# A change to a kernel

A Trainium2 kernel in raw Bass. Each change is traced through the code before it is run; then its result is given, and at the end why.

## The inputs

From the reference program:

~~~python
D_MODEL = 1024
BATCH = 1
SEQ = 256
DEPTH = 2
N_A_LAYERS = DEPTH // 2
N_B_LAYERS = DEPTH - N_A_LAYERS
N_META = 16
EPS = 1e-6
NEG_INF = -1e30
D_FF = 2816
GLA_HEADS = 4
GLA_DK = D_MODEL // 2 // GLA_HEADS
GLA_DV = D_MODEL // GLA_HEADS
GLA_QK = GLA_HEADS * GLA_DK
GLA_V = GLA_HEADS * GLA_DV
GLA_RANK = 16
GLA_TAU = 16.0
GLA_IN = 2 * GLA_QK + 2 * GLA_V + GLA_RANK
CHUNK = 64
N_Q_HEADS = 16
N_KV_HEADS = 4
HEAD_DIM = 64
GROUP = N_Q_HEADS // N_KV_HEADS
WINDOW = 128
ROT_DIM = HEAD_DIM // 4
ROPE_THETA = 500000.0
DEPTH_2 = 1
HG_HEADS = 4
HG_DK = 128
HG_DV = 128
HG_KEY_WIDTH = HG_HEADS * HG_DK
HG_WIDTH = HG_HEADS * HG_DV
HG_CHUNK = 64
MB_HEADS = 8
MB_DH = 64
MB_WIDTH = MB_HEADS * MB_DH
MB_BLOCK = 256
MB_TOPK = 3
MB_QCHUNK = 16
REL_BUCKETS = 32
REL_MAX_DIST = 128
N_GROUPS = 4
EXPERTS_PER_GROUP = 8
N_EXPERTS = N_GROUPS * EXPERTS_PER_GROUP
TOP_K = 2
EXPERT_HIDDEN = 512
MOE_BLOCK = 128
DN_ALPHA = (2.0 * DEPTH_2) ** 0.25
DN_BETA = (8.0 * DEPTH_2) ** -0.25
def setup_inputs(seed=0):
    out = dict(first_inputs(seed))
    for name, value in second_inputs(seed + 1).items():
        if name != "x":
            out[name + "_2"] = value
    return out
def setup_inputs(seed=0):
    import zlib
    import numpy as np
    out = dict(_drawn_inputs(seed))
    spreads = {}
    factors = {'gla_norm': 2.706,
     'kv_norm': 3.182,
     'swa_sinks': 8.0,
     'b_in_2': 8.0,
     'lb_logits_2': 7.995,
     'hg_norm_g_2': 3.565,
     'rel_bias_2': 3.22,
     'b_group_2': 38.335,
     'b_expert_2': 24.197,
     'ln2_b_2': 2.809}
    for name, (base, spread) in spreads.items():
        noise = np.random.default_rng([zlib.crc32(name.encode()), seed]).standard_normal(out[name].shape)
        drawn = base * np.exp(spread * noise) if base else spread * noise
        out[name] = __import__('jax').numpy.asarray(drawn.astype(out[name].dtype))
    for name, factor in factors.items():
        out[name] = (out[name] * factor).astype(out[name].dtype)
    return out
~~~

## The kernel

This version passes the check below. Parts that the changes do not touch are left out, as marked.

~~~python
from contextlib import ExitStack
import numpy as np
import concourse.bass as bass
from concourse import mybir
F32 = mybir.dt.float32
F32R = mybir.dt.float32r
I32 = mybir.dt.int32
U32 = mybir.dt.uint32
ALU = mybir.AluOpType
ACT = mybir.ActivationFunctionType
AX = mybir.AxisListType.X
P = 128
D = 1024
KT = D // P
SEQ = 256
# ... lines 16 to 18 left out
FT = FF // P
EPS = 1e-6
LN_EPS = 1e-5
GH, GDK, GDV, CH = 4, 128, 256, 64
RANK = 16
NEG = -1e30
ALPHA = float(2.0 ** 0.25)
# ... lines 26 to 31 stand in the diff
RAW = 2
PARTS = 4
UNIT = 2 * KT * P
OUT_UNIT = FT * P
HALF = OUT_UNIT // 2
EXP_UNITS = 3
PIECE = 2 * UNIT
C_COLS = {}
for _name, _n in (("ident", P), ("ones", P), ("rot", P), ("pairmask", P), ("upper", P), ("iota", 2 * SLOTS),
                  ("reset_g", TA), ("reset_h", SEQ), ("cos", TA), ("sin", TA),
                  ("swa0", P + META), ("swa1", SEQ + META), ("ninf", SEQ), ("onehot", 384)):
    C_COLS[_name] = (sum(n for _, n in C_COLS.values()), _n)
NC_COLS = sum(n for _, n in C_COLS.values())
LEVELS = [64, 32, 16, 8, 4, 2, 1, 0]
P_COLS = {}
for _name, _n in (("gains", 96), ("kv_norm", KT), ("b_gate", GH), ("gla_norm", 2), ("w_lr", KT * RANK),
# ... lines 48 to 51 left out
def constants():
# ... lines 53 to 57 left out
    part = np.where(d < 8, i + 8, i - 8)
    m = i[d < 16]
    c["rot"][part[m], m] = 1
    s, t = i[:, None], i[None, :]
    c["pairmask"][:] = (s // CH == t // CH) & (s <= t)
    c["upper"][:] = s < t
    c["iota"][:] = np.arange(2 * SLOTS)
    col = np.arange(TA)
    c["reset_g"][:] = col % CH != 0
    c["reset_h"][:] = np.arange(SEQ) % P != 0
    inv = np.float32(500000.0) ** (-np.arange(0, 16, 2, dtype=np.float32) / np.float32(16))
    pos = np.where(col < SEQ, col + META, col - SEQ).astype(np.float32)
    ang = pos[None, :] * inv[d % 8][:, None]
# ... lines 71 to 98 left out
        self.banks, self.base = banks, {b: uses[b] for b in banks}
        for i in range(n):
            uses[banks[i % len(banks)]] += 1
    def at(self, i, it=0, body=0):
        b = self.banks[i % len(self.banks)]
        return b, self.base[b] + i // len(self.banks) + it * (body // len(self.banks))
def two_blocks(nc, xT, w_units, w_out_units, w_gate_up, w_down, table, levels, params, rows, out):
    ctx = ExitStack()
    with ctx:
        def sb(name, shape, dt=F32):
            return ctx.enter_context(nc.sbuf_tensor(name, shape, dt))
        def sem(name):
            return ctx.enter_context(nc.semaphore(name))
        h = sb("h", [P, KT * TA])
        x_hi = sb("x_hi", [P, KT * TA], F32R)
        x_lo = sb("x_lo", [P, KT * TA], F32R)
# ... lines 115 to 119 left out
        rs = sb("rs", [P, TA])
        kT = sb("kT", [P, 2, TA])
        vs = sb("vs", [P, 3, 256])
        small = sb("small", [P, 320])
        cst = sb("cst", [P, NC_COLS])
# ... lines 125 to 129 left out
        with before_moe as early:
# ... lines 131 to 134 left out
            w_lo = eb("w_lo", [P, PARTS * HALF], F32R)
            with ExitStack() as ffn_only:
                hid_hi = ffn_only.enter_context(nc.sbuf_tensor("hid_hi", [P, FT * TA], F32R))
# ... lines 138 to 144 stand in the diff
        bias_rows = nc.dram_tensor("bias_rows", [8, P * 384], F32, kind="Internal").ap()
        def C(name, a=0, b=None, parts=slice(0, P)):
            at, n = C_COLS[name]
            return cst[parts, at + a:at + (n if b is None else b)]
# ... lines 149 to 154 left out
        place = [0]
# ... lines 156 to 161 left out
        R_SUM, R_BIAS, LN_STATS, LN_MV = slice(110, 146), slice(146, 182), 184, 208
        LN_RS, LN_STD, LN_NEG, LN_SHIFT = slice(212, 214), slice(214, 216), slice(216, 218), slice(218, 220)
        m_lg, m_lb = zg[:, 0:D], zg[:, D:2 * D]
# ... lines 165 to 194 left out
        place[0] = 0
# ... lines 196 to 200 left out
        place[0] = 0
# ... lines 202 to 216 left out
        place[0] = 0
        def moe_room(n):
            at = place[0]
# ... lines 220 to 227 stand in the diff
                        ("o2", 64), ("gtop", 2), ("top1", 2), ("top2", 2), ("place", 2), ("ev", 2), ("pg", 2),
                        ("w1", 2), ("w2", 2), ("dest", 4), ("cnt", 32), ("nb", 32), ("end", 32), ("beg", 32),
                        ("eb", MAXB), ("cmp", MAXB * 32)):
# ... lines 231 to 246 stand in the diff
        consts_in, params_in, x_in, levels_in, rows_in, ln2_in = (
            sem(n) for n in ("consts_in", "params_in", "x_in", "levels_in", "rows_in", "ln2_in"))
        bias_out, bias_in, out_stored = sem("bias_out"), sem("bias_in"), sem("out_stored")
        full = [sem(f"full{b}") for b in range(8)]
        evac = [sem(f"evac{b}") for b in range(8)]
        landed = [sem(f"landed{s}") for s in range(RAW)]
        hi_made, lo_made, hw_made = sem("hi_made"), sem("lo_made"), sem("hw_made")
        e_landed = [sem(f"e_landed{s}") for s in range(2 * EXP_UNITS)]
        half_begun = sem("half_begun")
        exp_begun = sem("exp_begun")
        ht_made, w_taken, yhi_made = sem("ht_made"), sem("w_taken"), sem("yhi_made")
        sq_made, sq_used, std_made = sem("sq_made"), sem("sq_used"), sem("std_made")
        squared, sums_made = sem("squared"), sem("sums_made")
        eps_set, eps_made, turned_back = sem("eps_set"), sem("eps_made"), sem("turned_back")
        xhi_made, scaled = sem("xhi_made"), sem("scaled")
        gate_silu, hid_made = sem("gate_silu"), sem("hid_made")
        x_ready, h_ready = sem("x_ready"), sem("h_ready")
        act_chain, dve_chain = sem("act_chain"), sem("dve_chain")
        soft_made, decay_in, decay_made = (sem(n) for n in ("soft_made", "decay_in", "decay_made"))
        q_roped, neg_max, exp_made, p_ready = (sem(n) for n in ("q_roped", "neg_max", "exp_made", "p_ready"))
        lb_in, lb_exp = sem("lb_in"), sem("lb_exp")
        hg_arg, hg_ln, lvl_in, lvl_exp, lvl_ready = (
            sem(n) for n in ("hg_arg", "hg_ln", "lvl_in", "lvl_exp", "lvl_ready"))
        ln1_out, ln1_in, ln1_cols, stats_made, ln_std, x_scale, x2_gained, x2_ready = (
# ... lines 271 to 276 stand in the diff
        fin_centred, fin_squared, fin_var, fin_std, out_ready = (
            sem(n) for n in ("fin_centred", "fin_squared", "fin_var", "fin_std", "out_ready"))
# ... lines 279 to 281 left out
        plan = {}
# ... lines 283 to 285 left out
        def tiles(name, banks, n):
            plan[name] = Tiles(uses, banks, n)
        tiles("stat0", [7], 1)
        tiles("rconst", [6], 1)
        tiles("bias", [4, 5], 8)
# ... lines 291 to 342 left out
        tiles("route", [3], 1)
        tiles("xtok", [4, 5, 6, 7], 4)
# ... lines 345 to 353 stand in the diff
            return min([v[0] for v in plan.values() if isinstance(v, tuple) and v[0] > first] + [N_UNITS]) - first
        keys = [key for key, val in plan.items() if isinstance(val, tuple)]
# ... lines 356 to 363 left out
        for key in keys:
            kind, row, first, n = int(key.startswith("out")), rows_at[key], plan[key][0], n_units_of(key)
            last = runs[-1] if runs else None
# ... lines 367 to 371 left out
        for kind, _, first, n in runs:
# ... lines 373 to 381 left out
        def _(sp):
# ... lines 383 to 402 left out
            def load_expert(e, slot, wait=None, of=range(EXP_UNITS)):
                for i in of:
                    if wait is not None:
                        sp.wait_ge(exp_begun, wait + i)
                    src = w_gate_up[bass.ds(e, 1), 4 * P * i:4 * P * (i + 1), :] if i < 2 else w_down[bass.ds(e, 1), :, :]
                    at = slot * EXP_UNITS + i
                    sp.dma_start(ring[:, at * PIECE:(at + 1) * PIECE],
                                 src.rearrange("a (p k) n -> p (a k n)", k=4)).then_inc(e_landed[at], 16)
            sp.wait_ge(x_ready, 12 * KT)
            load_expert(1, 1, of=(2,))
            sp.wait_ge(lo_made, 2 * N_UNITS)
            load_expert(0, 0, of=(0,))
            t = plan["wo"][1].at(7)
            sp.wait_ge(full[t[0]], t[1] + 1)
# ... lines 417 to 423 stand in the diff
                    load_expert(e, j, 2 * EXP_UNITS * pair + EXP_UNITS * (j - 2) + 2)
        @block.gpsimd
        def _(pool):
            for i in (6, 7):
                pool.wait_ge(evac[plan["bias"].at(i)[0]], plan["bias"].at(i)[1] + 1)
# ... lines 429 to 438 left out
            for i in range(2):
                with nc.allow_non_contiguous_dma(reason="gains in the order of the gathered tiles"):
                    pool.dma_start(small[:, 272 + 8 * i:280 + 8 * i].rearrange("p (a k) -> p a k", k=4),
                                   ln1_rows[0, i * D:(i + 1) * D].rearrange("(a f k) -> f a k", a=2, k=4)).then_inc(ln1_cols, 16)
# ... lines 443 to 450 left out
            pool.dma_start(zg[:, 0:2 * D], ln1_rows.to_broadcast([P, 2 * D])).then_inc(ln1_in, 16)
            t = plan["wo"][1].at(7)
            pool.wait_ge(full[t[0]], t[1] + 1)
            pool.dma_start(m_g, rows[:, 1024:2048]).then_inc(ln2_in, 16)
# ... lines 455 to 466 stand in the diff
        def _(pe):
            def mm(out_ap, lhsT, rhs, start, stop):
                return nc.tensor.matmul(out_ap, lhsT, rhs, start=start, stop=stop, skip_group_check=True)
            def turn(out_ap, in_ap):
                k = in_ap.shape[0]
                return nc.tensor.transpose(out_ap, in_ap, C("ident", 0, k, slice(0, k)))
            def free(t):
                if not isinstance(t[1], int) or t[1] > 0:
                    pe.wait_ge(evac[t[0]], t[1])
                return ps[t[0]]
            def taken(t):
                pe.wait_ge(evac[t[0]], t[1] + 1)
# ... lines 479 to 553 left out
                    m = mm(bank[:, 0:w], C("ones"), tile(zg, i, w), i == 0, i == 1)
# ... lines 555 to 560 left out
            X, HID = (x_hi, x_lo), (hid_hi, hid_lo)
# ... lines 562 to 676 left out
                mm(bank[:, 0:TA], C("ones"), tile(g_sq, 2 * i, TA), True, False)
                mm(bank[:, 0:TA], C("ones"), tile(g_sq, 2 * i + 1, TA), False, True).then_inc(full[t[0]], 1)
# ... lines 679 to 692 left out
                mm(bank[:, 0:TA], C("rot"), tile(s_kraw, i, TA), True, True).then_inc(full[t[0]], 1)
# ... lines 694 to 842 left out
            t_route = plan["route"].at(0)
            def tokens(m):
                taken(T.at(m))
                x_tiles = [plan["xtok"].at(2 * p + m // 4) for p in range(2)]
# ... lines 847 to 859 left out
                if m == KT - 1:
                    r.then_inc(full[t_route[0]], 1)
# ... lines 862 to 867 left out
                if 1 <= j < 3:
                    tokens_2(j - 1)
# ... lines 870 to 899 stand in the diff
                        hs = slice(64 * n, 64 * n + 64)
# ... lines 901 to 920 stand in the diff
                pe.wait_ge(evac[7], E_BASE[7] + b)
                combine()
                pe.wait_ge(pw_made, b + 1)
                for p in range(2):
                    m = turn(ps[7][:, p * P:(p + 1) * P], m_PW[:, (2 * s + p) * P:(2 * s + p + 1) * P])
                m.then_inc(pw_turned, 1)
                pe.wait_ge(evac[5], E_BASE[5] + b + 1)
# ... lines 928 to 964 stand in the diff
            chain, ahead = [0], [0]
            def did(ins):
                ins.then_inc(act_chain, 1)
                chain[0] += 1
            def own():
                act.wait_ge(act_chain, chain[0])
            def filled(t):
                act.wait_ge(full[t[0]], t[1] + 1)
                return ps[t[0]]
# ... lines 974 to 993 left out
            def operands(n, w, gain_of, also=None):
# ... lines 995 to 1007 left out
                if n:
                    nc.scalar.activation(sq[:, 0, 0:w], var[:, 0:w], ACT.Square,
                                         scale=float((EPS * D / P) ** 0.5)).then_inc(eps_made, 1)
# ... lines 1011 to 1016 left out
            def root_stat(n, w, columns=False):
# ... lines 1018 to 1024 left out
                if n % 2 or n == 0:
                    nc.scalar.activation((var if n else std)[:, 0:w], bank[:, 0:w], ACT.Sqrt, bias=small[:, 264:265],
                                         scale=1.0 / D).then_inc(evac[t[0]], 1)
                else:
                    nc.scalar.activation(std[:, 0:w], bank[:, 0:w], ACT.Sqrt, scale=1.0 / D).then_inc(evac[t[0]], 1)
            def branch_out(name, n, g, table, w, per=2):
                u0, T = plan[name]
                nc.scalar.preload_act_table(ACT.Sqrt)
                for m in range(KT):
# ... lines 1034 to 1039 left out
                    nc.scalar.activation(tile(zg, m, w), bank[:, 0:w], ACT.Copy,
                                         scale=gain(g, m, table)).then_inc(evac[t[0]], 1)
# ... lines 1042 to 1186 left out
            for i in range(4):
# ... lines 1188 to 1191 left out
                nc.scalar.activation(b_kf[:, i * SEQ:(i + 1) * SEQ], bank[:, 0:SEQ], ACT.Sigmoid, scale=-1.0,
                                     bias=small[:, 12 + i:13 + i]).then_inc(evac[t[0]], 1)
# ... lines 1194 to 1225 left out
            split_to(N_UNITS)
            nc.scalar.preload_act_table(ACT.Sqrt)
            act.wait_ge(stats_made, 1)
# ... lines 1229 to 1273 stand in the diff
                                     accum_out=small[:, 100 + p:101 + p]).then_inc(fin_squared, 1)
            act.wait_ge(fin_var, 1)
            nc.scalar.activation(small[:, 104:106], small[:, 102:104], ACT.Sqrt).then_inc(fin_std, 1)
            for p in range(2):
                act.wait_ge(out_ready, p + 1)
                act.dma_start(out[0, p * P:(p + 1) * P, :], m_o[:, p * D:(p + 1) * D]).then_inc(out_stored, 16)
            act.wait_ge(out_stored, 32)
        @block.vector
        def _(dve):
            chain, ahead, stds, highs, sums, turns = [0], [0], [0], [0], [0], [0]
            v = nc.vector
            def did(ins):
                ins.then_inc(dve_chain, 1)
                chain[0] += 1
                return chain[0]
            def own(c=None):
                dve.wait_ge(dve_chain, chain[0] if c is None else c)
            def then(ins):
                did(ins)
                own()
            def filled(t):
                dve.wait_ge(full[t[0]], t[1] + 1)
                return ps[t[0]]
            def mine(t):
                dve.wait_ge(evac[t[0]], t[1] + 1)
# ... lines 1299 to 1351 left out
            def sum_squares(w):
# ... lines 1353 to 1356 left out
                last = v.tensor_tensor(z4[:, 0:2, 0:w], z4[:, 0:2, 0:w], z4[:, 2:4, 0:w], ALU.add)
                if sums[0] > 1:
                    then(last)
                    dve.wait_ge(eps_made, sums[0] - 1)
                    last = v.tensor_tensor(tile(zg, 0, w), tile(zg, 0, w), sq[:, 0, 0:w], ALU.add)
# ... lines 1362 to 1365 left out
            def residual(name, n, w, factor_of=None, dst=(x_hi, x_lo), per=2):
# ... lines 1367 to 1381 left out
                steps = []
# ... lines 1383 to 1476 left out
                s = v.tensor_tensor_scan(tile(g_b, i, TA), C("reset_g"), tile(g_e2, i, TA), 0.0, ALU.mult, ALU.add)
# ... lines 1478 to 1480 left out
            e4 = g_e2.rearrange("p (h t) -> p h t", h=GH)
# ... lines 1482 to 1694 left out
            for n in range(8):
                half = LEVELS[n] if n < 7 else P
# ... lines 1697 to 1701 left out
                if n < 7:
                    last = v.tensor_tensor(d3[:, :, 1, :], b3[:, :, 1, :], ref, ALU.subtract)
                else:
                    last = v.tensor_copy(d3[:, :, 1, :], b3[:, :, 1, :])
# ... lines 1706 to 1735 left out
            for j in range(2):
                split_to(plan["mq"][0] + j + 1)
                for i in range(4 * j, 4 * j + 4):
                    last = v.tensor_tensor(b_bias[:, i * SEQ:(i + 1) * SEQ], b_bias[:, i * SEQ:(i + 1) * SEQ], C("ninf"),
# ... lines 1740 to 1784 left out
            for i in range(KT):
# ... lines 1786 to 1789 left out
                mine(t)
                did(v.tensor_tensor(tile(zg, i, SEQ), tile(zg, i, SEQ), gate, ALU.add))
# ... lines 1792 to 1797 stand in the diff
                    for p in range(2):
                        v.bn_stats(small[:, LN_STATS + 12 * p:LN_STATS + 12 * p + 6], filled(plan["xtok"].at(2 * p))[:, :])
# ... lines 1800 to 1809 stand in the diff
            then(last)
            for p in range(2):
                last = v.bn_aggr(small[:, LN_MV + 2 * p:LN_MV + 2 * p + 2], small[:, LN_STATS + 12 * p:LN_STATS + 12 * p + 12])
            last.then_inc(stats_made, 1)
# ... lines 1814 to 1817 left out
            lg = r_["lg"]
            for p in range(2):
                last = v.scalar_tensor_tensor(lg[:, p * 36:(p + 1) * 36], small[:, R_SUM], small[:, 216 + p:217 + p],
                                              bank[:, p * 64:p * 64 + 36], ALU.mult, ALU.add)
            last.then_inc(evac[t[0]], 1)
# ... lines 1823 to 1830 left out
            def two(x):
                return x.rearrange("p (a n) -> p a n", a=2)
# ... lines 1833 to 1865 stand in the diff
            t = plan["pos"].at(0)
            bank = filled(t)
            v.scalar_tensor_tensor(two(r_["em"]), r_["beg"].rearrange("p (a n) -> p a n", a=1).to_broadcast([P, 2, 32]),
                                   float(SLOTS), two(bank[:, 0:64]), ALU.mult, ALU.add).then_inc(evac[t[0]], 1)
            mine(t)
            for one, tmp in (("o1", "tmp"), ("o2", "tmp2")):
                did(v.tensor_tensor(r_[tmp], r_["em"], r_[one], ALU.mult))
            own()
            for k, tmp in enumerate(("tmp", "tmp2")):
                did(v.tensor_reduce(r_["dest"][:, 2 * k:2 * k + 2], two(r_[tmp]), AX, ALU.add))
            own()
            def col(x, i):
# ... lines 1878 to 1919 stand in the diff
            then(v.reciprocal(r_["pg"], r_["pg"]))
            dve.wait_ge(route_exp, 2)
            then(v.tensor_scalar(r_["w1"], r_["ev"], 1.0, None, ALU.add))
            then(v.reciprocal(r_["w1"], r_["w1"]))
            then(v.tensor_tensor(r_["w1"], r_["w1"], r_["pg"], ALU.mult))
            then(v.tensor_tensor(r_["w2"], r_["w1"], r_["ev"], ALU.mult))
            weigh().then_inc(parts_made, 1)
# ... lines 1927 to 1946 stand in the diff
                    v.tensor_tensor(m_h.rearrange("p (k f) -> p k f", k=2), ps[5][:, 256:512].rearrange("p (f k) -> p k f", k=2),
                                    m_sg.rearrange("p (k f) -> p k f", k=2), ALU.mult).then_inc(evac[5], 1)
                    dve.wait_ge(pw_turned, b + 1)
# ... lines 1950 to 1957 stand in the diff
                    dve.wait_ge(full[7], E_BASE[7] + b + 1)
                    v.tensor_scalar(m_y[0], ps[7][:, :], m_w[:, 0:1], None, ALU.mult).then_inc(yhi_made, 1)
# ... lines 1960 to 1984 left out
def kernel(x, meta_tokens, norm_gains, w_ffn_in, w_ffn_out, gla_w_in, gla_w_gate, gla_b_gate, gla_norm, gla_w_out,
# ... lines 1986 to 2005 left out
    w2 = a["w_in_2"][0]
# ... lines 2007 to 2056 left out
~~~

## The check

Each version is built for the chip and then run in the instruction-level simulator with its race detector on. The run must end, and the outputs must be finite and agree with the reference within bounds. A version can fail by a data race, a semaphore race, a deadlock, NaN or inf, wrong values, a read of memory that it has not written, or a refusal by the build. The simulator fills memory that was never written with NaN and refuses most reads of bytes that still belong to an earlier tile. The race detector takes semaphore waits and drains, with what follows from them, as order. Queue order serves between TensorE's matmuls and transposes, except in the row-tile case below; on another engine it does not order a compute instruction's write after an earlier compute instruction's read, whatever the distance. It also counts as data races, when nothing orders them, two engines on one PSUM bank and 32-partition quadrant, reads included; two matmuls from different row tiles of one tiling mode into one bank and quadrant; and two Pool instructions in which different Q7 cores both read or both write the same 16 partitions, the cores being counted from each operand's start partition. A wait on an engine's compute instruction covers its earlier compute instructions. Most reads of SBUF or PSUM bytes last written under another tensor's name are refused, padding included.

## Change 1, to the kernel above

~~~diff
--- before.py
+++ after.py
@@ -26,6 +26,7 @@
 NE, EH = 32, 512
 ARENA = 19008
 SLOTS = 64
+QUAD = 4 * SLOTS
 MAXB = NE + 2 * SEQ // SLOTS
 SWA_ROW = P + SEQ + 2 * META
 MOBA_ROW = P + SEQ
@@ -138,7 +139,9 @@
                 hid_lo = ffn_only.enter_context(nc.sbuf_tensor("hid_lo", [P, FT * TA], F32R))
             arena = eb("arena", [P, ARENA])
         ring = sb("ring", [P, 2 * EXP_UNITS * PIECE])
-        moe = sb("moe", [P, RAW * OUT_UNIT + 2 * PARTS * HALF + ARENA - 2 * EXP_UNITS * PIECE])
+        m_xhi = sb("m_xhi", [P, 2 * D], F32R)
+        m_xlo = sb("m_xlo", [P, 2 * D], F32R)
+        moe = sb("moe", [P, RAW * OUT_UNIT + 2 * PARTS * HALF + ARENA - 2 * EXP_UNITS * PIECE - 4 * D])
         meta_i = sb("meta_i", [1, MAXB + 8], I32)
         ps = [ctx.enter_context(nc.psum_tensor(f"ps{b}", [P, 512], F32)) for b in range(8)]
         ln1_rows = nc.dram_tensor("ln1_rows", [1, 2 * D], F32, kind="Internal").ap()
@@ -220,8 +223,8 @@
             place[0] += n
             assert place[0] <= moe.shape[1], place[0]
             return moe[:, at:at + n]
-        m_x = moe_room(2 * D)
-        m_g, m_b = moe_room(D), moe_room(D)
+        at = C_COLS["reset_g"][0]
+        m_g, m_b = cst[:, at:at + D], cst[:, at + D:at + 2 * D]
         m_r = moe_room(2200)
         r_, at_ = {}, 64
         for name, n in (("lg", 72), ("gl", 8), ("gt", 8), ("g1", 8), ("ge", 8), ("em", 64), ("tmp", 64), ("tmp2", 64), ("o1", 64),
@@ -231,16 +234,14 @@
             r_[name] = m_r[:, at_:at_ + n]
             at_ += n
         assert at_ <= 2200, at_
-        m_P = moe_room(2 * P)
-        m_PW = moe_room(4 * P)
+        m_P = x_lo[:, 512:512 + 2 * QUAD]
+        m_PW = moe_room(8 * P)
         m_w = moe_room(4)
-        m_t = moe_room(6 * P)
+        m_t = moe_room(6 * QUAD)
         m_zero = moe_room(P)
-        m_xT = moe_room(KT * P)
-        m_h = moe_room(256)
-        m_sg = moe_room(256)
-        m_turn = moe_room(256)
-        m_hT = m_turn
+        m_xT = moe_room(KT * QUAD)
+        m_iota = moe_room(QUAD)
+        m_h, m_sg, m_hT = vs[:, 0, :], vs[:, 1, :], vs[:, 2, :]
         m_y, m_pT = (x_hi[:, 0:512], x_lo[:, 0:512]), x_hi[:, 512:512 + 2 * P]
         m_o = h[:, 0:2 * D]
         b_br = arena[:, 2 * FT * TA:2 * FT * TA + 8 * 384]
@@ -271,6 +272,7 @@
             sem(n) for n in ("ln1_out", "ln1_in", "ln1_cols", "stats_made", "ln_std", "x_scale", "x2_gained", "x2_ready"))
         route_in, route_exp, m_ready, table_ready = (
             sem(n) for n in ("route_in", "route_exp", "m_ready", "table_ready"))
+        rows_lo, g_full, g_made = sem("rows_lo"), sem("g_full"), sem("g_made")
         p_made, pw_made, pw_turned, parts_made, moved = (
             sem(n) for n in ("p_made", "pw_made", "pw_turned", "parts_made", "moved"))
         y_ready, y_zeroed, silu_made, y_done = (sem(n) for n in ("y_ready", "y_zeroed", "silu_made", "y_done"))
@@ -345,9 +347,8 @@
         tiles("pos", [5], 1)
         tiles("cnt", [6], 1)
         N_UNITS = units.n
-        tiles("e_gather", [4], 1)
-        tiles("e_gather_2", [5], 1)
         E_BASE = {b: uses[b] for b in range(4, 8)}
+        GATHER = (4, 5, 6, 4)
         block = ctx.enter_context(nc.Block())
         def n_units_of(key):
             first = plan[key][0]
@@ -417,7 +418,7 @@
             load_expert(0, 0, of=(1, 2))
             load_expert(1, 1, of=(0, 1))
             sp.wait_ge(table_ready, 1)
-            n_pairs = sp.value_load(meta_i[0:1, MAXB:MAXB + 1], min_val=4, max_val=MAXB // 2)
+            n_pairs = sp.value_load(meta_i[0:1, MAXB + 1:MAXB + 2], min_val=4, max_val=MAXB // 2)
             with sp.Fori(1, n_pairs) as pair:
                 for j in range(2):
                     e = sp.value_load(meta_i[0:1, bass.ds(2 * pair + j, 1)], min_val=0, max_val=NE - 1)
@@ -455,12 +456,10 @@
             pool.dma_start(m_b, rows[:, 2048:3072]).then_inc(ln2_in, 16)
             pool.wait_ge(ln1_in, 16)
             pool.wait_ge(silu_made, 4)
-            in_order = "p (a k f) -> p a f k"
+            pool.wait_ge(rows_lo, 4)
             for p in range(2):
                 o = m_o[:, p * D:(p + 1) * D]
-                o3, g3 = (x.rearrange("p (a f k) -> p a f k", a=2, k=4) for x in (o, m_lg))
-                nc.gpsimd.tensor_tensor(o3, m_x[:, p * D:(p + 1) * D].rearrange(in_order, a=2, k=4), g3, ALU.mult)\
-                    .then_inc(x2_gained, 1)
+                nc.gpsimd.tensor_tensor(o, o, m_lg, ALU.mult).then_inc(x2_gained, 1)
                 pool.wait_ge(x2_gained, p + 1)
                 nc.gpsimd.tensor_tensor(o, o, m_lb, ALU.add).then_inc(x2_ready, 1)
         @block.tensor
@@ -870,30 +869,35 @@
             tokens_2(3)
             pe.wait_ge(y_ready, 1)
             for i in range(4):
-                if i == 3:
-                    taken(t_route)
+                taken(T.at((6, 7, 5)[i]) if i < 3 else t_route)
                 m = mm(ps[i][:, :], m_zero, cst[:, 0:512], True, False)
             m.then_inc(y_zeroed, 1)
             for _ in range(4):
                 mm(ps[0][:, :], m_zero, cst[:, 0:512], False, False)
             pe.wait_ge(m_ready, 1)
+            t = plan["cnt"].at(0)
+            bank = free(t)
+            M0, M1 = m_r[:, 0:32], m_r[:, 32:64]
+            mm(bank[:, 0:32], C("ones"), M0, True, False)
+            mm(bank[:, 0:32], C("ones"), M1, False, True).then_inc(full[t[0]], 1)
             t = plan["pos"].at(0)
             bank = free(t)
-            M0, M1 = m_r[:, 0:32], m_r[:, 32:64]
             mm(bank[:, 0:32], C("upper"), M0, True, True)
             mm(bank[:, 32:64], C("upper"), M1, True, False)
             mm(bank[:, 32:64], C("ones"), M0, False, True).then_inc(full[t[0]], 1)
-            t = plan["cnt"].at(0)
-            bank = free(t)
-            mm(bank[:, 0:32], C("ones"), M0, True, False)
-            mm(bank[:, 0:32], C("ones"), M1, False, True).then_inc(full[t[0]], 1)
-            def gather(bank, half):
-                for i in range(4):
-                    kt = 4 * half + i
+            for _ in range(3):
+                mm(ps[0][:, :], m_zero, cst[:, 0:512], False, False)
+            def gather(q, n):
+                bank = ps[GATHER[q]]
+                if q == 3:
+                    pe.wait_ge(g_made, 4 * n + 1)
+                for j in range(2):
+                    kt = 2 * q + j
                     for p in range(2):
-                        m = mm(bank[:, i * P:(i + 1) * P], m_x[:, p * D + kt * P:p * D + (kt + 1) * P],
-                               m_P[:, p * P:(p + 1) * P], p == 0, p == 1)
-                return m
+                        for x in (m_xhi, m_xlo):
+                            m = mm(bank[:, j * QUAD:(j + 1) * QUAD], x[:, p * D + kt * P:p * D + (kt + 1) * P],
+                                   m_P[:, p * QUAD:(p + 1) * QUAD], p == 0 and x is m_xhi, p == 1 and x is m_xlo)
+                m.then_inc(g_full, 1)
             def combine():
                 for p in range(2):
                     for n in range(2):
@@ -901,20 +905,21 @@
                         for y in m_y:
                             m = mm(ps[2 * p + n][:, :], m_pT[hs, p * P:(p + 1) * P], y[hs, :], False, False)
                 return m
-            def expert(pair, s):
-                b = 2 * pair + s
-                if s == 0:
-                    pe.wait_ge(evac[4], E_BASE[4] + b)
+            def expert(quad, s):
+                b, r = 4 * quad + s, s % 2
+                use = 32 * quad + 16 * (s // 2) + 16
                 pe.wait_ge(evac[5], E_BASE[5] + b)
                 for i in range(2):
-                    pe.wait_ge(e_landed[s * EXP_UNITS + i], 8 * (b - s) + 16)
+                    pe.wait_ge(e_landed[r * EXP_UNITS + i], use)
                     for kk in range(4):
                         k = 4 * i + kk
+                        if s == 0 and k in (0, 4, 6):
+                            pe.wait_ge(g_made, 4 * quad + max(2, k // 2 + 1))
                         for j in range(2):
-                            a = (s * EXP_UNITS + i) * PIECE + kk * D
+                            a = (r * EXP_UNITS + i) * PIECE + kk * D
                             wt = ring[:, a:a + D].rearrange("p (g f j k) -> p g j f k", g=2, j=2, k=2)[:, :, j]
                             m = mm(ps[5][64 * j:64 * j + 64, :].rearrange("p (g f k) -> p g f k", g=2, k=2),
-                                   m_xT[:, k * P + s * 64:k * P + s * 64 + 64], wt, k == 0, k == KT - 1)
+                                   m_xT[:, k * QUAD + s * 64:k * QUAD + s * 64 + 64], wt, k == 0, k == KT - 1)
                             if kk == 0 and j == 0:
                                 m.then_inc(exp_begun, 1)
                 m.then_inc(full[5], 1)
@@ -928,37 +933,39 @@
                 for c in range(2):
                     m = turn(ps[6][:, c * P:(c + 1) * P], m_h[:, c * P:(c + 1) * P])
                 m.then_inc(full[6], 1)
-                if s == 0:
-                    pe.wait_ge(p_made, pair + 2)
-                else:
-                    pe.wait_ge(evac[4], E_BASE[4] + b)
-                gather(ps[4], s).then_inc(full[4], 1)
+                if s == 3:
+                    pe.wait_ge(p_made, quad + 2)
+                    gather(0, quad + 1)
+                    gather(1, quad + 1)
                 pe.wait_ge(ht_made, b + 1)
+                if s == 3:
+                    gather(2, quad + 1)
+                    gather(3, quad + 1)
                 pe.wait_ge(w_taken, b + 1)
-                pe.wait_ge(e_landed[s * EXP_UNITS + 2], 8 * (b - s) + 16)
+                pe.wait_ge(e_landed[r * EXP_UNITS + 2], use)
                 for i in range(2):
                     for kk in range(2):
                         k = 2 * i + kk
                         for n in range(2):
-                            a = (s * EXP_UNITS + 2) * PIECE + k * D + n * 512
+                            a = (r * EXP_UNITS + 2) * PIECE + k * D + n * 512
                             m = mm(ps[7][64 * n:64 * n + 64, :], m_hT[:, kk * P + 64 * i:kk * P + 64 * i + 64],
                                    ring[:, a:a + 512], k == 0, k == 3)
                             if k == 0 and n == 0:
                                 m.then_inc(exp_begun, 1)
                 m.then_inc(full[7], 1)
-            for i in range(4):
-                taken(plan["xtok"].at(i))
             pe.wait_ge(p_made, 1)
-            for half, name in enumerate(("e_gather", "e_gather_2")):
-                t = plan[name].at(0)
-                gather(free(t), half).then_inc(full[t[0]], 1)
+            for i in (4, 5, 6):
+                pe.wait_ge(evac[i], E_BASE[i])
+            for q in range(4):
+                pe.wait_ge(rows_lo, 2 if q < 2 else 4)
+                gather(q, 0)
             pe.wait_ge(table_ready, 1)
-            n_pairs = pe.value_load(meta_i[0:1, MAXB:MAXB + 1], min_val=4, max_val=MAXB // 2)
-            taken(plan["cnt"].at(0))
-            with pe.Fori(0, n_pairs) as pair:
-                for s in range(2):
-                    expert(pair, s)
-            pe.wait_ge(evac[7], E_BASE[7] + 2 * n_pairs)
+            n_quads = pe.value_load(meta_i[0:1, MAXB:MAXB + 1], min_val=2, max_val=MAXB // 4)
+            pe.wait_ge(y_ready, 2)
+            with pe.Fori(0, n_quads) as quad:
+                for s in range(4):
+                    expert(quad, s)
+            pe.wait_ge(evac[7], E_BASE[7] + 4 * n_quads)
             combine().then_inc(y_done, 1)
         @block.scalar
         def _(act):
@@ -1229,45 +1236,43 @@
             nc.scalar.activation(small[:, LN_STD], small[:, LN_MV + 1:LN_MV + 4:2], ACT.Sqrt, bias=small[:, 265:266])\
                 .then_inc(ln_std, 1)
             act.wait_ge(x_scale, 1)
-            for i in range(4):
+            for i in (0, 2, 1, 3):
                 t = plan["xtok"].at(i)
                 a = (i // 2) * D + (i % 2) * 512
-                nc.scalar.activation(m_x[:, a:a + 512].rearrange("p (k f) -> p k f", k=4),
-                                     filled(t)[:, :].rearrange("p (f k) -> p k f", k=4), ACT.Identity,
-                                     scale=small[:, 212 + i // 2:213 + i // 2],
-                                     bias=small[:, 218 + i // 2:219 + i // 2]).then_inc(evac[t[0]], 1)
+                rs, shift = small[:, 212 + i // 2:213 + i // 2], small[:, 218 + i // 2:219 + i // 2]
+                nc.scalar.activation(m_xhi[:, a:a + 512].rearrange("p (k f) -> p k f", k=4),
+                                     filled(t)[:, :].rearrange("p (f k) -> p k f", k=4), ACT.Identity, scale=rs, bias=shift)
+                nc.scalar.activation(m_o[:, a:a + 512], ps[t[0]][:, :], ACT.Identity, scale=rs, bias=shift)\
+                    .then_inc(evac[t[0]], 1)
             act.wait_ge(route_in, 1)
             nc.scalar.activation(r_["ge"], r_["ge"], ACT.Exp).then_inc(route_exp, 1)
             act.wait_ge(route_in, 2)
             nc.scalar.activation(r_["ev"], r_["ev"], ACT.Exp).then_inc(route_exp, 1)
-            def gathered(bank, half, done):
-                for i in range(4):
-                    kt = 4 * half + i
-                    e = nc.scalar.activation(m_xT[:, kt * P:(kt + 1) * P], bank[:, i * P:(i + 1) * P], ACT.Identity,
-                                             scale=small[:, 272 + kt:273 + kt], bias=small[:, 280 + kt:281 + kt])
-                e.then_inc(done, 1)
+            def gathered(q, n):
+                act.wait_ge(g_full, 4 * n + q + 1)
+                for j in range(2):
+                    kt = 2 * q + j
+                    e = nc.scalar.activation(m_xT[:, kt * QUAD:(kt + 1) * QUAD], ps[GATHER[q]][:, j * QUAD:(j + 1) * QUAD],
+                                             ACT.Identity, scale=small[:, 272 + kt:273 + kt], bias=small[:, 280 + kt:281 + kt])
+                e.then_inc(g_made, 1)
             act.wait_ge(ln1_cols, 32)
+            for q in range(4):
+                gathered(q, 0)
+            nc.scalar.preload_act_table(ACT.Silu)
             act.wait_ge(table_ready, 1)
-            n_pairs = act.value_load(meta_i[0:1, MAXB:MAXB + 1], min_val=4, max_val=MAXB // 2)
-            for half, name in enumerate(("e_gather", "e_gather_2")):
-                t = plan[name].at(0)
-                gathered(filled(t), half, evac[t[0]])
-            nc.scalar.preload_act_table(ACT.Silu)
-            with act.Fori(0, n_pairs) as pair:
-                for s in range(2):
-                    b = 2 * pair + s
+            n_quads = act.value_load(meta_i[0:1, MAXB:MAXB + 1], min_val=2, max_val=MAXB // 4)
+            with act.Fori(0, n_quads) as quad:
+                for s in range(4):
+                    b = 4 * quad + s
                     act.wait_ge(full[5], E_BASE[5] + b + 1)
                     act.wait_ge(evac[5], E_BASE[5] + b)
                     nc.scalar.activation(m_sg.rearrange("p (k f) -> p k f", k=2), ps[5][:, 0:256].rearrange("p (f k) -> p k f", k=2),
                                          ACT.Silu).then_inc(silu_made, 1)
-                    if s == 1:
-                        act.wait_ge(full[4], E_BASE[4] + b)
-                        gathered(ps[4], 0, evac[4])
                     act.wait_ge(full[6], E_BASE[6] + b + 1)
                     nc.scalar.activation(m_hT, ps[6][:, 0:256], ACT.Copy).then_inc(ht_made, 1)
-                    if s == 1:
-                        act.wait_ge(full[4], E_BASE[4] + b + 1)
-                        gathered(ps[4], 1, evac[4])
+                    if s == 3:
+                        for q in range(4):
+                            gathered(q, quad + 1)
             for p in range(2):
                 act.wait_ge(fin_centred, p + 1)
                 nc.scalar.activation(zg[:, p * D:(p + 1) * D], m_o[:, p * D:(p + 1) * D], ACT.Square,
@@ -1792,6 +1797,9 @@
             own()
             for i in range(KT):
                 to_x(i, tile(zg, i, SEQ), SEQ)
+            v.memset(m_zero, 0.0).then_inc(y_ready, 1)
+            for i in range(QUAD // P):
+                did(v.tensor_scalar(m_iota[:, i * P:(i + 1) * P], C("iota"), float(i * P), None, ALU.add))
             for i in range(KT):
                 split_to(plan["wo"][0] + i // 2 + 1)
                 if i == 6:
@@ -1800,10 +1808,6 @@
                 t = plan["wo"][1].at(i)
                 v.scalar_tensor_tensor(tile(h, i, SEQ), tile(h, i, SEQ), ALPHA, filled(t)[:, 0:SEQ], ALU.mult, ALU.add)\
                     .then_inc(evac[t[0]], 1)
-            did(v.memset(m_zero, 0.0))
-            did(v.tensor_scalar(m_pT, cst[:, 0:2 * P], 0.0, None, ALU.mult))
-            did(v.tensor_scalar(m_y[0], cst[:, 0:512], 0.0, None, ALU.mult))
-            v.tensor_scalar(m_y[1], cst[:, 0:512], 0.0, None, ALU.mult).then_inc(y_ready, 1)
             for p in range(2):
                 last = v.bn_stats(small[:, LN_STATS + 12 * p + 6:LN_STATS + 12 * p + 12],
                                   filled(plan["xtok"].at(2 * p + 1))[:, :])
@@ -1833,33 +1837,40 @@
             def spread(col, n):
                 return col.rearrange("p (a n) -> p a n", n=1).to_broadcast([P, 2, n])
             def first_max(x, n, top, tmp, one):
-                then(v.tensor_reduce(top, two(x), AX, ALU.max))
-                then(v.tensor_tensor(two(tmp), two(x), spread(top, n), ALU.is_equal))
+                then(v.tensor_reduce(top, x, AX, ALU.max))
+                then(v.tensor_tensor(two(tmp), x, spread(top, n), ALU.is_equal))
                 places = C("iota", 0, n).rearrange("p (a n) -> p a n", a=1).to_broadcast([P, 2, n])
                 then(v.scalar_tensor_tensor(two(tmp), two(tmp), -64.0, places, ALU.mult, ALU.add))
                 then(v.tensor_reduce(r_["place"], two(tmp), AX, ALU.min))
                 then(v.tensor_tensor(two(one), two(tmp), spread(r_["place"], n), ALU.is_equal))
-            did(v.tensor_copy(two(r_["gl"]), two(lg)[:, :, 0:4]))
-            then(v.tensor_copy(two(r_["em"]), two(lg)[:, :, 4:36]))
-            first_max(r_["gl"], 4, r_["gtop"], r_["gt"], r_["g1"])
-            v.tensor_tensor(two(r_["ge"]), two(r_["gl"]), spread(r_["gtop"], 4), ALU.subtract).then_inc(route_in, 1)
+            gl, em = two(lg)[:, :, 0:4], two(lg)[:, :, 4:36]
+            first_max(gl, 4, r_["gtop"], r_["gt"], r_["g1"])
+            v.tensor_tensor(two(r_["ge"]), gl, spread(r_["gtop"], 4), ALU.subtract).then_inc(route_in, 1)
             then(v.tensor_scalar(r_["g1"], r_["g1"], -NEG, NEG, ALU.mult, ALU.add))
-            e3 = r_["em"].rearrange("p (a n) -> p a n", n=8)
-            then(v.tensor_tensor(e3, e3, r_["g1"].rearrange("p (a n) -> p a n", n=1).to_broadcast([P, 8, 8]), ALU.add))
-            first_max(r_["em"], 32, r_["top1"], r_["tmp"], r_["o1"])
-            then(v.scalar_tensor_tensor(r_["em"], r_["o1"], 3 * NEG, r_["em"], ALU.mult, ALU.add))
-            first_max(r_["em"], 32, r_["top2"], r_["tmp"], r_["o2"])
+            e4 = em.rearrange("p a (g n) -> p a g n", n=8)
+            then(v.tensor_tensor(e4, e4, r_["g1"].rearrange("p (a g n) -> p a g n", a=2, n=1).to_broadcast([P, 2, 4, 8]), ALU.add))
+            first_max(em, 32, r_["top1"], r_["tmp"], r_["o1"])
+            then(v.scalar_tensor_tensor(em, two(r_["o1"]), 3 * NEG, em, ALU.mult, ALU.add))
+            first_max(em, 32, r_["top2"], r_["tmp"], r_["o2"])
             v.tensor_tensor(m_r[:, 0:64], r_["o1"], r_["o2"], ALU.add).then_inc(m_ready, 1)
             v.tensor_tensor(r_["ev"], r_["top2"], r_["top1"], ALU.subtract).then_inc(route_in, 1)
+            def rows_low(half):
+                for p in range(2):
+                    mine(plan["xtok"].at(2 * p + half))
+                    a = p * D + half * 512
+                    v.tensor_tensor(m_xlo[:, a:a + 512].rearrange("p (k f) -> p k f", k=4),
+                                    m_o[:, a:a + 512].rearrange("p (f k) -> p k f", k=4),
+                                    m_xhi[:, a:a + 512].bitcast(F32).rearrange("p (k f) -> p k f", k=4),
+                                    ALU.subtract).then_inc(rows_lo, 1)
+            rows_low(0)
             t = plan["cnt"].at(0)
-            cnt = filled(t)[:, 0:32]
-            then(v.tensor_scalar(r_["nb"], cnt, 0.0, None, ALU.is_gt))
-            for j in range(1, SEQ // SLOTS):
-                last = v.scalar_tensor_tensor(r_["nb"], cnt, float(SLOTS * j), r_["nb"], ALU.is_gt, ALU.add)
-                if j < SEQ // SLOTS - 1:
-                    then(last)
-            last.then_inc(evac[t[0]], 1)
+            per = SEQ // SLOTS
+            over = r_["cmp"][:, 0:32 * per].rearrange("p (e j) -> p e j", j=per)
+            cnt = filled(t)[:, 0:32].rearrange("p (e j) -> p e j", j=1).to_broadcast([P, 32, per])
+            steps = C("iota", 0, per).rearrange("p (e j) -> p e j", e=1).to_broadcast([P, 32, per])
+            v.scalar_tensor_tensor(over, steps, float(SLOTS), cnt, ALU.mult, ALU.is_lt).then_inc(evac[t[0]], 1)
             mine(t)
+            then(v.tensor_reduce(r_["nb"], over, AX, ALU.add))
             then(v.scalar_tensor_tensor(r_["nb"], C("iota", 0, 32), 2.0, r_["nb"], ALU.is_lt, ALU.max))
             then(v.tensor_tensor_scan(r_["end"], C("ones", 0, 32), r_["nb"], 0.0, ALU.mult, ALU.add))
             then(v.tensor_tensor(r_["beg"], r_["end"], r_["nb"], ALU.subtract))
@@ -1878,42 +1889,47 @@
                 return r_[x][:, i:i + 1]
             def choose():
                 for p in range(2):
-                    e = v.tensor_scalar(m_t[:, p * P:(p + 1) * P], C("iota"), col("dest", p), None, ALU.is_equal)
+                    e = v.tensor_scalar(m_t[:, p * QUAD:(p + 1) * QUAD], m_iota, col("dest", p), None, ALU.is_equal)
                 return e
             def choose_2():
                 for p in range(2):
-                    e = v.scalar_tensor_tensor(m_P[:, p * P:(p + 1) * P], C("iota"), col("dest", 2 + p),
-                                               m_t[:, p * P:(p + 1) * P], ALU.is_equal, ALU.add)
+                    e = v.scalar_tensor_tensor(m_P[:, p * QUAD:(p + 1) * QUAD], m_iota, col("dest", 2 + p),
+                                               m_t[:, p * QUAD:(p + 1) * QUAD], ALU.is_equal, ALU.add)
                 return e
             def weigh():
                 for p in range(2):
-                    v.tensor_scalar(m_t[:, (2 + p) * P:(3 + p) * P], C("iota"), col("dest", p), col("w1", p),
+                    v.tensor_scalar(m_t[:, (2 + p) * QUAD:(3 + p) * QUAD], m_iota, col("dest", p), col("w1", p),
                                     ALU.is_equal, ALU.mult)
-                    e = v.tensor_scalar(m_t[:, (4 + p) * P:(5 + p) * P], C("iota"), col("dest", 2 + p), col("w2", p),
+                    e = v.tensor_scalar(m_t[:, (4 + p) * QUAD:(5 + p) * QUAD], m_iota, col("dest", 2 + p), col("w2", p),
                                         ALU.is_equal, ALU.mult)
                 return e
             def weigh_2(s):
                 for p in range(2):
-                    a, b = (m_t[:, at * P + s * 64:at * P + s * 64 + 64].rearrange("p (a s) -> p a s", a=1)
+                    a, b = (m_t[:, at * QUAD + s * 64:at * QUAD + s * 64 + 64].rearrange("p (a s) -> p a s", a=1)
                             .to_broadcast([P, 2, 64]) for at in (2 + p, 4 + p))
                     at = slice((2 * s + p) * P, (2 * s + p + 1) * P)
                     e = v.tensor_tensor(m_PW[:, at].rearrange("p (a s) -> p a s", a=2), a, b, ALU.add)
                 return e
             def move_on():
-                return v.tensor_scalar(r_["dest"], r_["dest"], -2.0 * SLOTS, None, ALU.add)
+                return v.tensor_scalar(r_["dest"], r_["dest"], -float(QUAD), None, ALU.add)
             choose().then_inc(parts_made, 1)
             dve.wait_ge(parts_made, 1)
             choose_2().then_inc(p_made, 1)
+            rows_low(1)
+            v.tensor_scalar(m_pT, cst[:, 0:2 * P], 0.0, None, ALU.mult)
+            v.tensor_scalar(m_y[0], cst[:, 0:512], 0.0, None, ALU.mult)
+            v.tensor_scalar(m_y[1], cst[:, 0:512], 0.0, None, ALU.mult).then_inc(y_ready, 1)
             cmp3 = r_["cmp"][0:1, :].rearrange("p (b e) -> p b e", e=32)
             then(v.tensor_tensor(cmp3, r_["end"][0:1, :].rearrange("p (a e) -> p a e", a=1).to_broadcast([1, MAXB, 32]),
                                  C("iota", 0, MAXB, slice(0, 1)).rearrange("p (b a) -> p b a", a=1).to_broadcast([1, MAXB, 32]),
                                  ALU.is_le))
             then(v.tensor_reduce(r_["eb"][0:1, :], cmp3, AX, ALU.add))
             then(v.tensor_scalar(meta_i[0:1, 0:MAXB], r_["eb"][0:1, :], float(NE - 1), None, ALU.min))
-            pairs = r_["cmp"][0:1, 0:MAXB]
-            then(v.tensor_scalar(pairs, C("iota", 0, MAXB, slice(0, 1)), 2.0, None, ALU.mult))
-            then(v.tensor_tensor(pairs, pairs, r_["end"][0:1, 31:32].to_broadcast([1, MAXB]), ALU.is_lt))
-            then(v.tensor_reduce(r_["place"][0:1, 0:1], pairs, AX, ALU.add))
+            quads = r_["cmp"][0:1, 0:MAXB]
+            then(v.scalar_tensor_tensor(quads, C("iota", 0, MAXB, slice(0, 1)), float(QUAD // SLOTS),
+                                        r_["end"][0:1, 31:32].to_broadcast([1, MAXB]), ALU.mult, ALU.is_lt))
+            then(v.tensor_reduce(r_["place"][0:1, 0:1], quads, AX, ALU.add))
+            did(v.tensor_scalar(meta_i[0:1, MAXB + 1:MAXB + 2], r_["place"][0:1, 0:1], 2.0, None, ALU.mult))
             v.tensor_copy(meta_i[0:1, MAXB:MAXB + 1], r_["place"][0:1, 0:1]).then_inc(table_ready, 1)
             dve.wait_ge(route_exp, 1)
             then(v.tensor_reduce(r_["pg"], two(r_["ge"]), AX, ALU.add))
@@ -1927,20 +1943,19 @@
             dve.wait_ge(parts_made, 2)
             dve.wait_ge(p_made, 1)
             move_on().then_inc(moved, 1)
-            weigh_2(0).then_inc(pw_made, 1)
-            weigh_2(1).then_inc(pw_made, 1)
+            for s in range(4):
+                weigh_2(s).then_inc(pw_made, 1)
             dve.wait_ge(table_ready, 1)
-            n_pairs = dve.value_load(meta_i[0:1, MAXB:MAXB + 1], min_val=4, max_val=MAXB // 2)
-            with dve.Fori(0, n_pairs) as pair:
-                for s in range(2):
-                    b = 2 * pair + s
+            n_quads = dve.value_load(meta_i[0:1, MAXB:MAXB + 1], min_val=2, max_val=MAXB // 4)
+            with dve.Fori(0, n_quads) as quad:
+                for s in range(4):
+                    b = 4 * quad + s
                     if s == 0:
-                        dve.wait_ge(moved, pair + 1)
-                        dve.wait_ge(pw_made, b + 2)
+                        dve.wait_ge(moved, quad + 1)
+                        dve.wait_ge(pw_made, b + 4)
                         choose().then_inc(parts_made, 1)
-                        dve.wait_ge(parts_made, b + 3)
-                        dve.wait_ge(full[4], E_BASE[4] + b)
-                        dve.wait_ge(full[5], E_BASE[5] + b)
+                        dve.wait_ge(parts_made, 2 * quad + 3)
+                        dve.wait_ge(g_full, 4 * quad + 4)
                         choose_2().then_inc(p_made, 1)
                         weigh().then_inc(parts_made, 1)
                     dve.wait_ge(silu_made, b + 1)
@@ -1950,8 +1965,8 @@
                     v.tensor_scalar(m_pT, ps[7][:, 0:2 * P], 0.0, None, ALU.is_gt)
                     v.tensor_reduce(m_w[:, 0:1], ps[7][:, 0:2 * P], AX, ALU.add).then_inc(w_taken, 1)
                     if s == 0:
-                        dve.wait_ge(parts_made, b + 4)
-                        dve.wait_ge(p_made, pair + 2)
+                        dve.wait_ge(parts_made, 2 * quad + 4)
+                        dve.wait_ge(p_made, quad + 2)
                         move_on().then_inc(moved, 1)
                     weigh_2(s).then_inc(pw_made, 1)
                     dve.wait_ge(w_taken, b + 1)
~~~

### Trace

1. Hunks in order.
 - QUAD = 256 slots.
 - `moe` gives up 4·D columns to new F32R tensors `m_xhi`, `m_xlo`.
 - `m_g`, `m_b` move into `cst`; `m_P` moves into `x_lo`; `m_h`, `m_sg`, `m_hT` move into `vs`; `m_PW`, `m_t`, `m_xT` grow; `m_iota` is new.
 - Semaphores `rows_lo`, `g_full`, `g_made` are new, and the two e_gather tiles go.
 - SP reads its trip count at MAXB+1.
 - Pool scales `m_o` in place.
 - PE: zeroing waits, cnt before pos, and a four-part gather over banks 4,5,6,4.
 - ACT writes `m_xhi` and `m_o`.
 - DVE: early `m_zero`, routing without copies, `rows_low`, and a quad loop.

2. Space. UNIT = 2048, OUT_UNIT = 2816, HALF = 1408, PIECE = 4096. Old `moe` was 5632+11264+19008−24576 = 11328 columns, and new is 7232. The two new tensors take exactly the difference. The printed rooms use 2200+1024+4+1536+128+2048+256 = 7196 ≤ 7232. The assertion holds by 36 columns.

3. `m_g`, `m_b` in `cst`. From `reset_g` the table holds 272+256+272+272+144+272+256+384 = 2128 columns, and 2048 are overwritten. `ident`, `ones`, `upper`, `iota` and the `cst[:, 0:512]` operand lie below column 768. Does anything still read the overwritten masks? The DMA follows `full` of `wo` tile 7. Masks, rotations, `ninf` and the bias rows feed attention, whose result feeds wo through its waits. Closed on the printed uses.

4. F32R operands. `m_P` is columns 512..1023 of `x_lo`, clear of `m_y[1]` at 0..511. Gather multiplies `m_xhi` and `m_xlo` by it, so both operands are F32R. Selection values are 0 or 1, and hi plus lo restores the row closely. `x_lo` was the wo operand. `choose_2` follows routing, which follows wo, so the old reads are over.

5. Are `m_zero` and `m_iota` written too early? Their bytes lie in the old arena, about columns 16540 and 18716. They now precede the wo loop. The `own()` before `to_x` covers the DVE's gate additions. The arena's layout is left out, but the printed lines show no later arena read.

6. ACT writes to `m_o`, which is `h`. Can PE still read `h`? `x_scale` follows `stats_made`, which follows `bn_stats` on all four xtok tiles, so every transpose ended. The route matmuls sit in left-out lines 847–859, and whether they precede the last xtok increment is not visible. DVE statistics read PSUM, not `h`. No fault is shown here; this is the chief unseen point.

7. Row order. The old Pool line sent `(a k f)` rows back to `(a f k)`; ACT now copies the bank directly, which is `(a f k)`. The gain `m_lg` is natural order too. `rows_low` views `m_o` as `(k f)` beside `m_xhi`, which agrees. Pool waits `rows_lo` 4, after the DVE's four reads, and `x2_gained` separates its multiply from its add.

8. Python name. `rs, shift = ...` makes `rs` local to the ACT function, hiding the tensor `rs`. A printed ACT line that uses the tensor would fail. None does, and a per-token [P, TA] factor is not an ACT scale, which the Trainium skill gives as an immediate or [P,1] pointer. Closed for the printed lines.

9. First gathers. PE waits `p_made` 1 and the E_BASE evacuations of banks 4,5,6, covering xtok, pos and cnt. q=0,1 use kt 0..3, all in half 0, and wait `rows_lo` 2; q=2,3 wait 4. q=3 reuses bank 4 and waits `g_made` 1, which ACT supplies before it waits for `table_ready`. Each bank holds two groups run one after the other, so the second `first_mm` clearing the bank's bits does no harm.

10. Quad 0. s=0 waits `g_made` 2, 3, 4 at k = 0, 4, 6, so both `m_xT` and banks 5 and 6 are released. At s=3, bank 5 is gathered after `evac[5]` ≥ base+4, and bank 6 after `ht_made` 4. Bank 4 waits `g_made` 5. ACT overwrites `m_xT` only after `g_full` 5, an increment behind s=3's gate/up matmuls. The last quad gathers once more into unused slots, and ACT drains it.

11. Selections. Quad 0: `parts_made` is 2 before, choose makes 3, weigh makes 4. Quad q waits 2q+3 and 2q+4, which match. `pw_made` starts at 4; quad 1 waits 8, after four `weigh_2`. `choose_2` waits `g_full` 4q+4 before it overwrites `m_P`. `move_on` waits for weigh and `p_made`, and steps by −256. Is there a cycle? PE at s=3 needs `p_made` q+2, made at the DVE's s=0 from gathers already issued. No cycle.

12. Ring. s=0,1 wait 32·quad+16 and s=2,3 wait 32·quad+32, which is one load per slot per pair. SP's count is doubled into MAXB+1 = 41, inside 48, before `table_ready`. The last pair of ten quads is 19, giving block 39 < 40.

13. Routing. 64j < cnt summed over j = 0..3 is the old block count. `cmp` has 1280 columns against 128 needed. The mask addition has three free dimensions, as the old Pool multiply had, and works in place on `lg` columns 4..35, away from `gl`. Quads count 4i < end, at least 2 since 512 assignments fill 8 blocks.

14. Zeroing. Banks 0,1,2 wait wo tiles 6,7,5 and bank 3 waits the route. `T`'s bank list is not printed; three banks 0..2 would fit. `combine` waits `y_ready` 2, after `m_pT` and both `m_y` parts are zero. `vs` holds first-block values long consumed.

15. Forecast. Counts, banks, space and first writers agree. The riskiest new access is ACT's write to `m_o` over `h`, ordered after the transposes by `act.wait_ge(x_scale, 1)`; the route matmuls' place stays unseen. A pass is expected, with a race there as the main alternative.

Verdict before the run: it passes the check (chance of passing: 70 in 100).

### Result

The version passed the check. It also gave the right result on a Trainium2 chip.

## Why change 1 passed

A near version was refused by the build:

~~~text
AssertionError: ran out of SBUF while allocating tensor arena (dt.float32[128, 19008]); need 76032B, have 75776B (base=153568, top=229344)
  line 2066, in kernel: two_blocks(nc, *aps, out)
  line 140, in two_blocks: arena = eb("arena", [P, ARENA])
  line 133, in eb: return early.enter_context(nc.sbuf_tensor(name, shape, dt))
~~~

From that version to this one:

~~~diff
--- before.py
+++ after.py
@@ -39,5 +39,5 @@
 PIECE = 2 * UNIT
 C_COLS = {}
-for _name, _n in (("ident", P), ("ones", P), ("rot", P), ("pairmask", P), ("upper", P), ("iota", QUAD),
+for _name, _n in (("ident", P), ("ones", P), ("rot", P), ("pairmask", P), ("upper", P), ("iota", 2 * SLOTS),
                   ("reset_g", TA), ("reset_h", SEQ), ("cos", TA), ("sin", TA),
                   ("swa0", P + META), ("swa1", SEQ + META), ("ninf", SEQ), ("onehot", 384)):
@@ -63,5 +63,5 @@
     c["pairmask"][:] = (s // CH == t // CH) & (s <= t)
     c["upper"][:] = s < t
-    c["iota"][:] = np.arange(QUAD)
+    c["iota"][:] = np.arange(2 * SLOTS)
     col = np.arange(TA)
     c["reset_g"][:] = col % CH != 0
@@ -241,4 +241,5 @@
         m_zero = moe_room(P)
         m_xT = moe_room(KT * QUAD)
+        m_iota = moe_room(QUAD)
         m_h, m_sg, m_hT = vs[:, 0, :], vs[:, 1, :], vs[:, 2, :]
         m_y, m_pT = (x_hi[:, 0:512], x_lo[:, 0:512]), x_hi[:, 512:512 + 2 * P]
@@ -1798,4 +1799,6 @@
                 to_x(i, tile(zg, i, SEQ), SEQ)
             v.memset(m_zero, 0.0).then_inc(y_ready, 1)
+            for i in range(QUAD // P):
+                did(v.tensor_scalar(m_iota[:, i * P:(i + 1) * P], C("iota"), float(i * P), None, ALU.add))
             for i in range(KT):
                 split_to(plan["wo"][0] + i // 2 + 1)
@@ -1887,16 +1890,16 @@
             def choose():
                 for p in range(2):
-                    e = v.tensor_scalar(m_t[:, p * QUAD:(p + 1) * QUAD], C("iota"), col("dest", p), None, ALU.is_equal)
+                    e = v.tensor_scalar(m_t[:, p * QUAD:(p + 1) * QUAD], m_iota, col("dest", p), None, ALU.is_equal)
                 return e
             def choose_2():
                 for p in range(2):
-                    e = v.scalar_tensor_tensor(m_P[:, p * QUAD:(p + 1) * QUAD], C("iota"), col("dest", 2 + p),
+                    e = v.scalar_tensor_tensor(m_P[:, p * QUAD:(p + 1) * QUAD], m_iota, col("dest", 2 + p),
                                                m_t[:, p * QUAD:(p + 1) * QUAD], ALU.is_equal, ALU.add)
                 return e
             def weigh():
                 for p in range(2):
-                    v.tensor_scalar(m_t[:, (2 + p) * QUAD:(3 + p) * QUAD], C("iota"), col("dest", p), col("w1", p),
+                    v.tensor_scalar(m_t[:, (2 + p) * QUAD:(3 + p) * QUAD], m_iota, col("dest", p), col("w1", p),
                                     ALU.is_equal, ALU.mult)
-                    e = v.tensor_scalar(m_t[:, (4 + p) * QUAD:(5 + p) * QUAD], C("iota"), col("dest", 2 + p), col("w2", p),
+                    e = v.tensor_scalar(m_t[:, (4 + p) * QUAD:(5 + p) * QUAD], m_iota, col("dest", 2 + p), col("w2", p),
                                         ALU.is_equal, ALU.mult)
                 return e
~~~

The place that failed is SBUF while `arena` is live. The near version held the 256 slot numbers in `cst` (`("iota", QUAD)`), and `cst` is allocated before `arena`. The message gives the room: 229344 − 153568 = 75776 bytes, against 19008 × 4 = 76032, so it was 256 bytes short.

This version keeps `("iota", 2 * SLOTS)`, 128 columns instead of 256. That returns 128 × 4 = 512 bytes per partition, so `arena` likely begins at 153056 and fits with 256 bytes over (the message prints only the failing base). The rule comes from the message: what is live together must fit below `top`.

All 256 slot numbers are then held in `m_iota = moe_room(QUAD)`, in space that exists only after `before_moe` closes. There the rooms come to 7196 of 7232 columns, and `m_xhi`, `m_xlo` and the smaller `moe` together keep the old size.

`m_iota` is filled by `v.tensor_scalar(m_iota[:, i * P:(i + 1) * P], C("iota"), float(i * P), None, ALU.add)`, offsets 0 and 128, under the name of `moe`. `did` counts it, and the later `own()` calls order it before `choose`. The bytes overlay the old arena, so the fill stands after the `to_x` loop.

The trace in hindsight. The forecast was right. Step 2 decided the space question for the change: 5632 + 11264 + 19008 − 24576 = 11328 and 7232 + 4096 = 11328, and the printed change leaves the width of `cst` as it was. It did not say that the earlier peak, with `arena` live, is itself only about 256 bytes from the limit. Step 5 placed `m_iota` rightly at arena column 18716.

Steps 3, 4, 5, 6, 8 and 14 rested in part on left-out lines: mask readers, the `wo` operand, arena readers, the route matmuls, uses of the tensor `rs`, and the bank list of `T`. The simulator pass, with its race detector, settles those doubts for the checker. The chip run shows the right result, not the absence of every race.

To carry over. When a change needs a longer constant table, find which tensors are live together at the tightest allocation and add up that peak in bytes; columns in a tensor that outlives the arena cost room there, while columns laid over the freed arena do not.
